# Transformer block with differential attention, gated pooling and squared-ReLU MLP

A Trainium2 kernel in Tile, and a series of changes to it. Each change is traced through the code, then its result is given.

The kernel runs one block over 512 tokens of width 1024, splitting most fp32 matmul operands into float32r `hi` and `lo` parts whose products TensorE sums in PSUM banks. It first projects v, derives the normalisation factors `rb` and `rcol`, and builds the rotary tables `cosR` and `sinR` by transposing `tk`. For each of eight heads, `qk` projects k (and q, which for head 0 is projected earlier into `q0`) and `rope` rotates both on VectorE, `attn` runs the two-map softmax over four query blocks, and `LAG` interleaves pooling and gate projections as fillers. After the output projection, `up` and `down` run the MLP in four quarters with a seven-product block scheme. Tiles share slots by tag, waits derived from tile accesses order engines and DMAs, and `after` adds issue-order edges.

## The inputs

The reference program's inputs, by name, type and shape:

~~~text
x: float32 [1, 512, 1024]
positions: int32 [1, 512]
norm_attn_g: float32 [1, 1024]
w_in: float32 [1, 1024, 5632]
lam_q1: float32 [1, 64]
lam_k1: float32 [1, 64]
lam_q2: float32 [1, 64]
lam_k2: float32 [1, 64]
subln_g: float32 [1, 128]
w_pool: float32 [1, 4, 128, 256]
pool_scale: float32 [1, 1024]
w_out: float32 [1, 1024, 1024]
norm_mlp_g: float32 [1, 1024]
w_up: float32 [1, 1024, 4096]
w_down: float32 [1, 4096, 1024]
final_norm_g: float32 [1024]
~~~

## The kernel

This version passes the check below.

~~~python
import math
from contextlib import ExitStack
import numpy as np
import concourse.bass as bass
import concourse.tile as tile
from concourse import mybir
from concourse._compat import with_exitstack
from concourse.masks import make_identity
F32 = mybir.dt.float32
F32R = mybir.dt.float32r
I32 = mybir.dt.int32
AF = mybir.ActivationFunctionType
ALU = mybir.AluOpType
AX = mybir.AxisListType
P = 128
S = 512
D = 1024
NK = D // P
H = 8
NT = S // P
EPS = 1e-6
LAM_INIT = 0.8 - 0.6 * math.exp(-0.3 * 0)
WINDOWS = (2, 4, 8, 16)
NEG = -3.0e38
MAGIC = 1.5 * 2.0**23
INV_FREQ = (1.0, 0.1939227432012558, 0.03760603070259094, 0.007292664609849453, 0.0014142135623842478,
            0.00027424818836152554, 5.3182957344688475e-05, 1.0313385246263351e-05)
def _pieces(v, n, bits=11):
    out = []
    for _ in range(n):
        e = math.floor(math.log2(abs(v)))
        q = 2.0 ** (e - bits + 1)
        p = math.floor(v / q) * q
        out.append(p)
        v -= p
    out.append(float(np.float32(v)))
    return out
SWAP = list(range(8, 16)) + list(range(0, 8)) + list(range(16, 32))
LAG = (2, 5, 7, 10, 12, 14, 15, 20)
@with_exitstack
def block_kernel(ctx, tc, xT, x_tok, gains, pos, consts, w_in, w_v, w_pool, w_out, w_up, w_dn, out):
    nc = tc.nc
    V, A, G, T = nc.vector, nc.scalar, nc.gpsimd, nc.tensor
    EXPLN = "natural_log_exp_and_others"
    def after(later, earlier):
        tc.add_manual_dep(
            later.ins, earlier.ins.name,
            mybir.DependencyInfo(mybir.DependencyClass.NoSync, mybir.DependencyReason.DATA), reason="issue order",
        )
    state = {}
    ctx1 = ExitStack()
    cp = ctx.enter_context(tc.tile_pool(name="cp", bufs=1))
    big = ctx.enter_context(tc.tile_pool(name="big", bufs=1))
    wp = ctx.enter_context(tc.tile_pool(name="wp", bufs=1))
    cf = ctx1.enter_context(tc.tile_pool(name="cf", bufs=1))
    tp = ctx1.enter_context(tc.tile_pool(name="tp", bufs=1))
    ps = ctx.enter_context(tc.tile_pool(name="ps", bufs=1, space=bass.MemoryType.PSUM))
    def bank(i, name):
        return ps.tile([P, S], F32, tag=f"b{i}", name=name)
    class Rot:
        def __init__(self, ids):
            self.ids, self.n = ids, 0
        def __call__(self, name):
            b = bank(self.ids[self.n % len(self.ids)], name)
            self.n += 1
            return b
    def B16(slot, dt, name):
        return big.tile([P, NK, S], dt, tag=f"s{slot}", name=name)
    def tmp(tag, name, shape=(P, S), dt=F32, bufs=2):
        return tp.tile(list(shape), dt, tag=tag, name=name, bufs=bufs)
    def f(ap):
        return ap.bitcast(F32)
    nraw, ctx1_open = [0], [1]
    def load_w(src, name, nsplit=1, parts=None):
        nraw[0] += 1
        third = nraw[0] % 3 == 0 and ctx1_open
        raw = (tp if third else wp).tile([P, 1024], F32, tag="wr3" if third else "wr", name=f"wr_{name}", bufs=1 if third else 2)
        if nsplit == 1:
            nc.sync.dma_start(out=raw, in_=src)
        else:
            w = 1024 // nsplit
            for i in range(nsplit)[parts or slice(None)]:
                nc.sync.dma_start(out=raw[:, i * w : (i + 1) * w], in_=src[:, i * w : (i + 1) * w])
        hi = wp.tile([P, 1024], F32R, tag="wh", name=f"wh_{name}", bufs=4)
        lo = wp.tile([P, 1024], F32R, tag="wl", name=f"wl_{name}", bufs=4)
        return raw, hi, lo
    def split_w(raw, hi, lo, sl=slice(0, 1024), eng=None):
        ins = A.copy(out=hi[:, sl], in_=raw[:, sl])
        (eng or G).tensor_tensor(out=lo[:, sl], in0=raw[:, sl], in1=f(hi)[:, sl], op=ALU.subtract)
        return ins
    def get_w(src, name, eng=None):
        raw, hi, lo = load_w(src, name)
        if eng == "dma":
            A.copy(out=hi, in_=raw)
            A.mul(out=lo, in_=f(hi), mul=-1.0)
            G.dma_start(out=lo, in_=src, accum_op=ALU.add)
        else:
            split_w(raw, hi, lo, eng=eng)
        return hi, lo
    def mm3(acc, hi, lo, rh, rl):
        for k in range(NK):
            c = slice(k * P, (k + 1) * P)
            T.matmul(acc, lhsT=hi[:, c], rhs=rh[:, k, :], start=k == 0, stop=False)
            T.matmul(acc, lhsT=hi[:, c], rhs=rl[k], start=False, stop=False)
        for k in range(NK):
            c = slice(k * P, (k + 1) * P)
            T.matmul(acc, lhsT=lo[:, c], rhs=rh[:, k, :], start=False, stop=k == NK - 1)
    con = cp.tile([P, 57], F32, name="con")
    g1c, g2c, gfc, pscc = (con[:, 8 * i : 8 * i + 8] for i in range(4))
    gt0 = tmp("g", "gx0", (P, 4, S), bufs=1)
    for i in range(2):
        nc.scalar.dma_start(out=gt0[:, 0, i * 256 : i * 256 + 256], in_=xT[0, :, i * 256 : i * 256 + 256])
    A.preload_act_table_set(EXPLN)
    nc.sync.dma_start(out=g1c, in_=consts[:, 0:8])
    wv0 = load_w(w_v[0, 0], "v0_0", 2, slice(0, 1))
    invc = con[:, 32:40]
    rcc = con[:, 40:56]
    subc = con[:, 56:57]
    posi = cf.tile([P, NT], I32, name="posi")
    xh = B16(0, F32R, "xh")
    xls = [big.tile([P, 4, S], F32R, tag=f"s1{i}", name=f"xl{i}") for i in "ab"]
    xl = [xls[k // 4][:, k % 4, :] for k in range(NK)]
    ident = cp.tile([P, P], F32, name="ident")
    make_identity(nc, ident)
    onesr = cp.tile([P, P], F32R, name="onesr")
    ones = f(onesr)
    G.memset(ones, 1.0)
    eps = cp.tile([P, 1], F32, name="eps")
    G.memset(eps, EPS)
    mask = cf.tile([P, S], F32, name="mask")
    G.memset(mask, 0.0)
    G.affine_select(
        out=mask[:, 384:512], in_=mask[:, 384:512], pattern=[[-1, P]],
        compare_op=ALU.is_ge, fill=NEG, base=0, channel_multiplier=1,
    )
    warm = bank(7, "warm")
    for _ in range(8):
        T.matmul(warm[:, :P], lhsT=ones, rhs=ones, start=True, stop=True)
    ssx = tmp("y", "ssx", bufs=1)
    vh = B16(2, F32R, "vh")
    vl = B16(3, F32R, "vl")
    rcol = cf.tile([P, NT, 2], F32, name="rcol")
    rb = cf.tile([P, S], F32, name="rb")
    def xprep(k):
        xt = gt0[:, k % 4, :]
        if k:
            state["x"] = nc.sync.dma_start(out=xt, in_=xT[k])
        for sl in (slice(0, 512),) if k else (slice(0, 256), slice(256, 512)):
            A.activation(out=xh[:, k, sl], in_=xt[:, sl], func=AF.Copy, scale=g1c[:, k : k + 1])
            V.scalar_tensor_tensor(
                out=xl[k][:, sl], in0=xt[:, sl], scalar=g1c[:, k : k + 1], in1=f(xh)[:, k, sl],
                op0=ALU.mult, op1=ALU.subtract,
            )
    def xsquare(k):
        xt = gt0[:, k % 4, :]
        if k == 0:
            ins = A.activation(out=ssx, in_=xt, func=AF.Square)
        else:
            sq = tmp("sq", f"sq{k}")
            ins = A.activation(out=sq, in_=xt, func=AF.Square)
            G.tensor_tensor(out=ssx, in0=ssx, in1=sq, op=ALU.add)
        return ins
    def rsqrt(dst, src, t, n):
        A.activation(out=dst, in_=src, func=AF.Ln, scale=1.0 / n, bias=eps)
        A.activation(out=dst, in_=dst, func=AF.Exp, scale=-0.5)
        A.activation(out=t, in_=dst, func=AF.Square, scale=1.0 / math.sqrt(n))
        V.scalar_tensor_tensor(out=t, in0=src, scalar=n * EPS, in1=t, op0=ALU.add, op1=ALU.mult)
        V.scalar_tensor_tensor(out=dst, in0=t, scalar=-3.0, in1=dst, op0=ALU.add, op1=ALU.mult)
    def q0_step(k):
        c = slice(k * P, (k + 1) * P)
        hi, lo = wq0[1:]
        T.matmul(q0, lhsT=hi[:, c], rhs=xh[:, k, :], start=k == 0, stop=False)
        T.matmul(q0, lhsT=hi[:, c], rhs=xl[k], start=False, stop=False)
        T.matmul(q0, lhsT=lo[:, c], rhs=xh[:, k, :], start=False, stop=k == NK - 1)
    q0 = bank(7, "q0")
    for n in range(2):
        accs = [bank((0, 1, 2, 3, 4, 5, 6, 0)[4 * n + t], f"v{n}_{t}") for t in range(NT)]
        for kk in range(4):
            if n == 0:
                xprep(2 * kk)
            if n == 0 and kk == 0:
                raw, hi, lo = wv0
                nc.sync.dma_start(out=raw[:, 512:], in_=w_v[0, 0, :, 512:])
            else:
                raw, hi, lo = load_w(w_v[n, kk], f"v{n}_{kk}", 2 if n == 0 else 1)
            for k2 in range(2):
                if n == 0 and k2 == 1:
                    xprep(2 * kk + 1)
                sl = slice(k2 * 512, k2 * 512 + 512)
                split = split_w(raw, hi, lo, sl, eng=V)
                k = 2 * kk + k2
                for t in range(NT):
                    tsl = slice(t * P, t * P + P)
                    T.matmul(accs[t], lhsT=xh[:, k, tsl], rhs=hi[:, sl], start=k == 0, stop=False)
                    T.matmul(accs[t], lhsT=xh[:, k, tsl], rhs=lo[:, sl], start=False, stop=False)
                    T.matmul(accs[t], lhsT=xl[k][:, tsl], rhs=hi[:, sl], start=False, stop=k == NK - 1)
                if n == 0:
                    after(xsquare(k), split)
                    if k > 3:
                        q0_step(k - 4)
            if n == 0 and kk == 1:
                wq0 = load_w(w_in[0], "q0", 2)
            if n == 0 and 0 < kk < 3:
                i = kk - 1
                split_w(*wq0, slice(i * 512, i * 512 + 512), eng=V)
        if n == 0:
            for k in range(4, NK):
                q0_step(k)
            pr = bank(4, "pr")
            T.matmul(pr, lhsT=ones, rhs=ssx, start=True, stop=True)
            rsqrt(rb, pr, tmp("sq", "nt1"), D)
            A.mul(out=rb, in_=rb, mul=-0.5)
            pc = bank(5, "pc")
            for t in range(NT):
                T.matmul(pc[:, 2 * t : 2 * t + 2], lhsT=ssx[:, t * P : t * P + P], rhs=ones[:, 0:2], start=True, stop=True)
            rct = cf.tile([P, NT, 2], F32, name="rct")
            rsqrt(rcol, pc[:, 0:8].rearrange("p (a b) -> p a b", a=NT), rct, D)
            A.mul(out=rcol, in_=rcol, mul=-0.5)
        for t in range(NT):
            vd = [v_[:, 4 * n : 4 * n + 4, t * P : t * P + P] for v_ in (vh, f(vh), vl)]
            av = accs[t].rearrange("p (h d) -> p h d", h=4)
            A.activation(out=vd[0], in_=av, func=AF.Copy, scale=rcol[:, t, 0:1])
            V.scalar_tensor_tensor(
                out=vd[2], in0=av, scalar=rcol[:, t, 0:1], in1=vd[1],
                op0=ALU.mult, op1=ALU.subtract,
            )
    lamv = tmp("pa", "lamv", (P, 4, 64), bufs=1)
    after(nc.sync.dma_start(out=con[:, 8:], in_=consts[:, 8:57]), state["x"])
    after(nc.sync.dma_start(out=lamv.rearrange("p a d -> p (a d)"), in_=consts[:, 57:]), state["x"])
    after(nc.sync.dma_start(out=posi, in_=pos), state["x"])
    lpr = tmp("pb", "lpr", (P, 2, 64), bufs=1)
    V.tensor_tensor(out=lpr, in0=lamv[:, 0:2, :], in1=lamv[:, 2:4, :], op=ALU.mult)
    lsum = cf.tile([P, 2], F32, name="lsum")
    V.reduce_sum(out=lsum, in_=lpr, axis=AX.X)
    A.activation(out=lsum, in_=lsum, func=AF.Exp)
    lvec = cf.tile([P, 1], F32, name="lvec")
    V.tensor_tensor(out=lvec, in0=lsum[:, 1:2], in1=lsum[:, 0:1], op=ALU.subtract)
    V.tensor_scalar(out=lvec, in0=lvec, scalar1=-LAM_INIT, scalar2=None, op0=ALU.add)
    V.tensor_scalar(out=subc, in0=subc, scalar1=-0.5 * (1.0 - LAM_INIT), scalar2=None, op0=ALU.mult)
    sh = [P, NT, 8]
    posf = cf.tile([P, NT], F32, name="posf")
    V.tensor_copy(out=posf, in_=posi)
    r_ = cf.tile(sh, F32, name="r_")
    k_ = cf.tile(sh, F32, name="k_")
    kh_ = cf.tile(sh, F32, name="kh_")
    V.tensor_tensor(
        out=r_, in0=posf.rearrange("p (t o) -> p t o", o=1).to_broadcast(sh),
        in1=invc.rearrange("p (o f) -> p o f", o=1).to_broadcast(sh), op=ALU.mult,
    )
    def rnd(dst, src, scale):
        V.tensor_scalar(out=dst, in0=src, scalar1=scale, scalar2=MAGIC, op0=ALU.mult, op1=ALU.add)
        V.tensor_scalar(out=dst, in0=dst, scalar1=-MAGIC, scalar2=None, op0=ALU.add)
    def submul(kk, c):
        V.scalar_tensor_tensor(out=r_, in0=kk, scalar=-c, in1=r_, op0=ALU.mult, op1=ALU.add)
    TP = 2.0 * math.pi
    rnd(k_, r_, 1.0 / (TP * 4096))
    rnd(kh_, k_, 1.0 / 512)
    V.tensor_scalar(out=kh_, in0=kh_, scalar1=512.0, scalar2=None, op0=ALU.mult)
    V.tensor_tensor(out=k_, in0=k_, in1=kh_, op=ALU.subtract)
    for c in _pieces(TP * 4096, 3):
        submul(kh_, c)
        submul(k_, c)
    rnd(k_, r_, 1.0 / TP)
    for c in _pieces(TP, 2):
        submul(k_, c)
    arg = cf.tile([P, 2, NT, 8], F32, name="arg")
    V.tensor_scalar(out=k_, in0=r_, scalar1=-1.0, scalar2=math.pi, op0=ALU.mult, op1=ALU.add)
    V.tensor_tensor(out=kh_, in0=r_, in1=k_, op=ALU.min)
    V.tensor_scalar(out=k_, in0=r_, scalar1=-1.0, scalar2=-math.pi, op0=ALU.mult, op1=ALU.add)
    V.tensor_tensor(out=arg[:, 1], in0=kh_, in1=k_, op=ALU.max)
    V.tensor_scalar(out=k_, in0=r_, scalar1=-1.0, scalar2=None, op0=ALU.mult)
    V.tensor_tensor(out=k_, in0=k_, in1=r_, op=ALU.max)
    V.tensor_scalar(out=arg[:, 0], in0=k_, scalar1=-1.0, scalar2=math.pi / 2, op0=ALU.mult, op1=ALU.add)
    sn = A.activation(out=arg, in_=arg, func=AF.Sin)
    after(A.preload_act_table_set(EXPLN), sn)
    tabs = []
    for i, fill in ((0, 1.0), (1, 0.0)):
        tk = tmp("q1", f"rt{i}", (P, NT, 2, 8, 8))
        G.memset(tk, fill)
        for c in range(2):
            for x_ in range(2):
                sc = -1.0 if (i == 1 and x_ == 0) else 1.0
                V.tensor_scalar(out=tk[:, :, c, x_, :], in0=arg[:, i], scalar1=sc, scalar2=None, op0=ALU.mult)
        pt = bank((3, 2)[i], f"pt{i}")
        for t in range(NT):
            T.transpose(out=pt[:, t * P : t * P + P], in_=tk[:, t].rearrange("p c x f -> p (c x f)"), identity=ident)
        tab = cf.tile([P, S], F32, name=f"tab{i}")
        V.tensor_tensor(out=tab, in0=pt, in1=rb, op=ALU.mult)
        tabs.append(tab)
    cosR, sinR = tabs
    acc = Rot((0, 1, 2))
    sbk = Rot((3, 4))
    tbk = Rot((5, 6))
    obk = Rot((7,))
    mh, ml = vh, vl
    wt_all = big.tile([P, 2, NT, S], F32R, tag="s4", name="wt")
    def rope(acc_, name):
        q1 = tmp("q1", f"q1{name}")
        V.tensor_tensor(out=q1, in0=acc_, in1=cosR, op=ALU.mult)
        sw = tmp("sw", f"sw{name}")
        V.stream_shuffle(out=sw, in_=acc_, mask=SWAP)
        V.tensor_tensor(out=sw, in0=sw, in1=sinR, op=ALU.mult)
        V.tensor_tensor(out=q1, in0=q1, in1=sw, op=ALU.add)
        return q1
    def proj(m, name, eng=None):
        hi, lo = get_w(w_in[m], name, eng)
        a_ = acc(name)
        mm3(a_, hi, lo, xh, xl)
        return a_
    lo_, hi_ = slice(0, 64), slice(64, 128)
    kzs = [cf.tile([P, 2, S], F32R, name=f"kz{i}") for i in range(2)]
    for kz in kzs:
        G.memset(f(kz)[hi_, 0, :], 0.0)
        G.memset(f(kz)[lo_, 1, :], 0.0)
    def qk(h):
        qs = tp.tile([P, 2, S], F32R, tag="qs", name=f"qs{h}", bufs=2)
        ks = tp.tile([P, 2, S], F32R, tag="ks", name=f"ks{h}", bufs=2)
        kz = kzs[h % 2]
        q = rope(proj(h, f"q{h}", V) if h else q0, f"q{h}")
        for c, own, oth in ((0, lo_, hi_), (1, hi_, lo_)):
            A.copy(out=qs[own, c, :], in_=q[own])
            V.tensor_tensor(out=qs[oth, c, :], in0=q[own], in1=f(qs)[own, c, :], op=ALU.subtract)
        k = rope(proj(8 + h, f"k{h}", V), f"k{h}")
        for c, own, oth in ((0, lo_, hi_), (1, hi_, lo_)):
            A.copy(out=kz[own, c, :], in_=k[own])
        for c, own, oth in ((0, lo_, hi_), (1, hi_, lo_)):
            A.copy(out=ks[oth, c, :], in_=f(kz)[own, c, :])
            V.tensor_tensor(out=ks[own, c, :], in0=k[own], in1=f(kz)[own, c, :], op=ALU.subtract)
        return qs, ks, kz
    def attn(h, qs, ks, kz):
        wt = wt_all
        for i in range(NT):
            N = (i + 1) * P
            qsl = slice(i * P, i * P + P)
            pr = tmp(f"p{i}", f"p{h}_{i}", (P, 2, N), bufs=1)
            st = tmp("st", f"st{h}_{i}", (P, 6), bufs=3)
            for c in range(2):
                s_ = sbk(f"s{h}_{i}_{c}")
                T.matmul(s_[:, :N], lhsT=qs[:, c, qsl], rhs=ks[:, c, :N], start=True, stop=False)
                T.matmul(s_[:, :N], lhsT=qs[:, c, qsl], rhs=kz[:, c, :N], start=False, stop=True)
                V.tensor_tensor_reduce(
                    out=pr[:, c, :N], in0=s_[:, :N], in1=mask[:, S - N :], scale=-0.125, scalar=-NEG,
                    op0=ALU.add, op1=ALU.min, accum_out=st[:, c : c + 1],
                )
                A.activation(out=pr[:, c, :N], in_=pr[:, c, :N], func=AF.Exp, scale=-1.0,
                             bias=st[:, c : c + 1], accum_out=st[:, 2 + c : 3 + c])
            V.reciprocal(out=st[:, 4:6], in_=st[:, 2:4])
            V.tensor_scalar(out=st[:, 5:6], in0=st[:, 5:6], scalar1=lvec, scalar2=None, op0=ALU.mult)
            A.activation(out=pr[:, 1, :N], in_=pr[:, 1, :N], func=AF.Copy, scale=st[:, 5:6])
            V.scalar_tensor_tensor(out=pr[:, 0, :N], in0=pr[:, 0, :N], scalar=st[:, 4:5], in1=pr[:, 1, :N],
                                   op0=ALU.mult, op1=ALU.add)
            t_ = tbk(f"t{h}_{i}")
            for j in range(i + 1):
                T.transpose(out=t_[:, j * P : j * P + P], in_=pr[:, 0, j * P : j * P + P], identity=ident)
            tv = t_[:, :N].rearrange("p (j q) -> p j q", q=P)
            A.copy(out=wt[:, 0, : i + 1, qsl], in_=tv)
            V.tensor_tensor(out=wt[:, 1, : i + 1, qsl], in0=tv, in1=f(wt)[:, 0, : i + 1, qsl], op=ALU.subtract)
        o_ = obk(f"o{h}")
        n = 0
        for vv, ww in ((vh, 0), (vl, 0), (vh, 1)):
            for j in range(NT):
                T.matmul(o_[:, j * P :], lhsT=vv[:, h, j * P : j * P + P], rhs=wt[:, ww, j, j * P :], start=n == 0, stop=n == 11,
                         skip_group_check=True)
                n += 1
        o = tmp("o", f"o{h}", bufs=2)
        A.copy(out=o, in_=o_)
        sqh = tmp("sqh", f"sqh{h}", dt=F32R, bufs=1)
        A.activation(out=sqh, in_=o_, func=AF.Square)
        sql = tmp("y", f"sql{h}", dt=F32R, bufs=1)
        sq = tmp("sq", f"sqo{h}")
        (V if h == H - 1 else G).tensor_tensor(out=sq, in0=o, in1=o, op=ALU.mult)
        (V if h == H - 1 else G).tensor_tensor(out=sql, in0=sq, in1=f(sqh), op=ALU.subtract)
        ss = obk(f"ss{h}")
        T.matmul(ss, lhsT=onesr, rhs=sqh, start=True, stop=False)
        T.matmul(ss, lhsT=onesr, rhs=sql, start=False, stop=True)
        y = tmp("y", f"y{h}", bufs=1)
        rsqrt(y, ss, sq, P)
        if h == H - 1:
            return o, y
        V.scalar_tensor_tensor(out=o, in0=o, scalar=subc, in1=y, op0=ALU.mult, op1=ALU.mult)
        return o, None
    def pool(g):
        w = WINDOWS[g]
        a_ = proj(24 + g, f"u{g}", "dma")
        pad = tmp("u", f"u{g}", (P, 16 + S), bufs=1)
        G.memset(pad[:, :16], 0.0)
        u = pad[:, 16:]
        V.tensor_tensor(out=u, in0=a_, in1=rb, op=ALU.mult)
        bufs_ = [tmp("pa", f"pa{g}", (P, 16 + S), bufs=1), tmp("pb", f"pb{g}", (P, 16 + S), bufs=1)]
        for b_ in bufs_[:g]:
            G.memset(b_[:, :16], 0.0)
        cur, s_ = pad, 1
        n = 0
        while s_ < w:
            nxt = bufs_[n % 2]
            G.tensor_tensor(out=nxt[:, 16:], in0=cur[:, 16:], in1=cur[:, 16 - s_ : 16 + S - s_], op=ALU.add)
            cur, s_, n = nxt, 2 * s_, n + 1
        win = cur[:, 16:]
        d = bufs_[n % 2][:, 16:]
        V.scalar_tensor_tensor(out=d, in0=win, scalar=1.0 / w, in1=u, op0=ALU.mult, op1=ALU.subtract)
        V.tensor_tensor(out=d[:, :w], in0=win[:, :w], in1=rcc[:, :w], op=ALU.mult)
        V.tensor_tensor(out=d[:, :w], in0=d[:, :w], in1=u[:, :w], op=ALU.subtract)
        dh = tmp("dh", f"dh{g}", dt=F32R, bufs=1)
        dl = tmp("dl", f"dl{g}", dt=F32R, bufs=1)
        A.copy(out=dh, in_=d)
        V.tensor_tensor(out=dl, in0=d, in1=f(dh), op=ALU.subtract)
        wr = tmp("wpr", f"wpr{g}", (P, 256), bufs=1)
        after(nc.sync.dma_start(out=wr, in_=w_pool[:, g, :]), state["x"])
        wph = wt_all[:, 0, 2, 0:256]
        wpl = wt_all[:, 1, 2, 0:256]
        A.copy(out=wph, in_=wr)
        V.tensor_tensor(out=wpl, in0=wr, in1=f(wph), op=ALU.subtract)
        return dh, dl, wph, wpl
    def gate(m, name, dst):
        a_ = proj(m, name, "dma")
        V.tensor_tensor(out=dst, in0=a_, in1=rb, op=ALU.mult)
    def merge(h, sg, a, sa, sp, dh, dl, wph, wpl):
        a, y = a
        if y is not None:
            V.scalar_tensor_tensor(out=a, in0=a, scalar=subc, in1=sa, op0=ALU.mult, op1=ALU.mult)
            V.tensor_tensor(out=a, in0=a, in1=y, op=ALU.mult)
        else:
            G.tensor_tensor(out=a, in0=a, in1=sa, op=ALU.mult)
        p_ = acc(f"pp{h}")
        c = slice((h % 2) * P, (h % 2) * P + P)
        first_ = T.matmul(p_, lhsT=wph[:, c], rhs=dh, start=True, stop=False)
        if h > 3:
            after(first_, sg)
        T.matmul(p_, lhsT=wph[:, c], rhs=dl, start=False, stop=False)
        T.matmul(p_, lhsT=wpl[:, c], rhs=dh, start=False, stop=True)
        V.scalar_tensor_tensor(out=sp, in0=p_, scalar=pscc[:, h : h + 1], in1=sp, op0=ALU.mult, op1=ALU.mult)
        V.tensor_tensor(out=a, in0=a, in1=sp, op=ALU.add)
        A.copy(out=mh[:, h, :], in_=a)
        V.tensor_tensor(out=ml[:, h, :], in0=a, in1=f(mh)[:, h, :], op=ALU.subtract)
    def filler_list():
        for g in range(4):
            def p_(g=g):
                state["gt", g] = tmp("g", f"g{g}", (P, 4, S), bufs=1)
                state["p", g] = pool(g)
            yield p_
            for i in range(4):
                h = 2 * g + i // 2
                def g_(g=g, i=i, h=h):
                    gate((28, 36)[i % 2] + h, ("ga", "gp")[i % 2] + str(h), state["gt", g][:, i])
                    if i == 3:
                        gt = state["gt", g]
                        sg = A.activation(out=gt, in_=gt, func=AF.Sigmoid)
                        after(A.preload_act_table_set(EXPLN), sg)
                        state["sg", g] = sg
                yield g_
    fillers = list(filler_list())
    nf = 0
    outs = {}
    cur = qk(0)
    for h in range(H):
        outs[h] = attn(h, *cur)
        cur = qk(h + 1) if h < H - 1 else None
        while nf < LAG[h]:
            fillers[nf]()
            nf += 1
            if nf % 5 == 0:
                g = nf // 5 - 1
                gt = state["gt", g]
                for i in range(2):
                    merge(2 * g + i, state["sg", g], outs[2 * g + i], gt[:, 2 * i], gt[:, 2 * i + 1], *state["p", g])
    ctx1.close()
    ctx1_open.clear()
    bk = ctx.enter_context(tc.tile_pool(name="bk", bufs=1, reuse_waits="tile"))
    HS = S // 2
    A11, A12, A22, A21, S1, S2, S3, S4 = range(8)
    x1 = big.tile([P, NT, D], F32, tag="s0", name="x1")
    def zf(name, dt=F32R):
        return bk.tile([P, 2, 4, HS], dt, tag="zf", name=name, bufs=4)
    hw = zf("hw", F32)
    h2 = zf("h2", F32).rearrange("p a b c -> p a (b c)")
    h2f = zf("h2f", F32)
    gab = [big.tile([P, j, 2, 4, HS], F32R, tag=t_, name=f"gab{j}") for j, t_ in ((1, "s1a"), (2, "s4"))]
    gss = [big.tile([P, 2, 2, 4, HS], F32R, tag=f"s{i}", name=f"gss{i}") for i in (2, 3)]
    gf = {}
    for form, g_, j in ((A11, gab[0], 0), (A12, gab[1], 0), (A22, gab[1], 1), (S1, gss[0], 0), (S2, gss[0], 1), (S3, gss[1], 0), (S4, gss[1], 1)):
        gf[form] = (g_[:, j, 0], g_[:, j, 1])
    rawz = bk.tile([P, 5, 4, HS], F32, name="rawz")
    R = [rawz[:, i] for i in range(5)]
    st = cp.tile([P, NT, 8], F32, name="st2")
    def gain(g, i):
        nc.sync.dma_start(out=g, in_=gains[i])
        return g, A.mul(out=g, in_=g, mul=-0.5)
    def square(t, n, junk):
        A.activation(out=junk, in_=x1[:, t, n * 512 : n * 512 + 512], func=AF.Square, accum_out=st[:, t, n : n + 1])
    def row_early(t, n):
        V.tensor_scalar(out=st[:, t, 2:3], in0=st[:, t, n : n + 1], scalar1=1.0 / D, scalar2=EPS, op0=ALU.mult, op1=ALU.add)
        V.tensor_scalar(out=st[:, t, 3:4], in0=st[:, t, n : n + 1], scalar1=D * EPS, scalar2=None, op0=ALU.add)
    def row_scale(t, n):
        src, r, u = (st[:, t, i : i + 1] for i in (n, 4, 5))
        A.activation(out=r, in_=src, func=AF.Ln, scale=1.0 / D, bias=st[:, t, 2:3])
        A.activation(out=r, in_=r, func=AF.Exp, scale=-0.5)
        state["rows"] = A.activation(out=u, in_=r, func=AF.Square, scale=1.0 / math.sqrt(D))
        V.scalar_tensor_tensor(out=u, in0=src, scalar=st[:, t, 3:4], in1=u, op0=ALU.add, op1=ALU.mult)
        V.scalar_tensor_tensor(out=r, in0=u, scalar=-3.0, in1=r, op0=ALU.add, op1=ALU.mult)
        return r
    def mm_rows(a_, t, k, w, start, stop):
        hi, lo = w
        sl, tsl = slice((k % 2) * 512, (k % 2) * 512 + 512), slice(t * P, t * P + P)
        T.matmul(a_, lhsT=mh[:, k, tsl], rhs=hi[:, sl], start=start, stop=False)
        T.matmul(a_, lhsT=mh[:, k, tsl], rhs=lo[:, sl], start=False, stop=False)
        T.matmul(a_, lhsT=ml[:, k, tsl], rhs=hi[:, sl], start=False, stop=stop)
    def x1_add(t, n, a_):
        xs = x1[:, t, n * 512 : n * 512 + 512]
        V.tensor_tensor(out=xs, in0=a_, in1=xs, op=ALU.add)
        square(t, n, R[t][:, 0:2, :].rearrange("p a t -> p (a t)"))
    def forms_h2(forms, x):
        w, u, a11, a12 = (h_[:, i, :, x] for h_ in (hw, h2f) for i in range(2))
        for form in forms:
            ins = None
            if form in (S2, S4):
                ins = V.scalar_tensor_tensor(out=w, in0=w, scalar=-1.0, in1=a11 if form == S2 else a12, op0=ALU.mult, op1=ALU.subtract)
            elif form == S3:
                ins = V.tensor_tensor(out=u, in0=a11, in1=u, op=ALU.subtract)
            if form in (S3, S4):
                after(ins, state[form - 1])
            hi, lo = (g_[:, :, x] for g_ in gf[form])
            A.copy(out=hi, in_=u if form == S3 else w)
            state[form] = V.tensor_tensor(out=lo, in0=u if form == S3 else w, in1=f(hi), op=ALU.subtract)
    po = [bank(t, f"po0_{t}") for t in range(NT)]
    for kk in range(4):
        w = get_w(w_out[0, kk], f"o0_{kk}", V if kk % 2 else "dma")
        for k in (2 * kk, 2 * kk + 1):
            for t in range(NT):
                mm_rows(po[t], t, k, w, k == 0, k == NK - 1)
    for t in range(NT):
        nc.sync.dma_start(out=x1[:, t, :], in_=x_tok[t])
    for t in range(NT):
        x1_add(t, 0, po[t])
        row_early(t, 0)
    g2b, _ = gain(R[4].rearrange("p b c -> p (b c)"), 0)
    ws = [get_w(w_out[1, kk], f"o1_{kk}", V) for kk in range(4)]
    for t in range(NT):
        a_ = bank(4 + t, f"po1_{t}")
        for k in range(NK):
            mm_rows(a_, t, k, ws[k // 2], k == 0, k == NK - 1)
        x1_add(t, 1, a_)
        V.scalar_tensor_tensor(out=h2[:, t % 2], in0=x1[:, t, :], scalar=row_scale(t, 1), in1=g2b, op0=ALU.mult, op1=ALU.mult)
        pv = []
        for b in range(2):
            pt = bank((t % 2) * 2 + b, f"h2T{t}_{b}")
            for j in range(4):
                k = 4 * b + j
                state["h2T"] = T.transpose(out=pt[:, j * P : j * P + P], in_=h2[:, t % 2, k * P : k * P + P], identity=ident)
            pv.append(pt.rearrange("p (j q) -> p j q", q=P))
        sl = slice((t % 2) * P, (t % 2) * P + P)
        if t > 1:
            A.copy(out=hw[:, 1, :, sl], in_=pv[0])
            V.tensor_tensor(out=hw[:, 0, :, sl], in0=pv[1], in1=hw[:, 1, :, sl], op=ALU.subtract)
            forms_h2((S1, S2), sl)
        if t == 3:
            forms_h2((S3,), slice(0, HS))
        for b in range(t // 2, 2):
            hi, lo = (gab[b][:, t // 2, i, :, sl] for i in range(2))
            A.copy(out=hi, in_=pv[b])
            part = V.tensor_tensor(out=lo, in0=pv[b], in1=f(hi), op=ALU.subtract)
            if t == 3:
                after(part, state[S3])
            if t < 2:
                A.copy(out=h2f[:, b, :, sl], in_=pv[b])
    acc = Rot((4, 5, 6, 7, 0, 1))
    m2 = [bank(2 + a, f"dm2_{a}") for a in range(2)]
    nparts = [2]
    first = []
    zform, zhi = {}, {}
    def weights(src, q, nm, order):
        def raw(b, tag="wr", pool=wp):
            if b == 2:
                both = big.tile([P, 2, 1024], F32, tag="s1b", name=f"wr21_{nm}{q}")
                tiles = [both[:, c] for c in range(2)]
            else:
                tiles = [pool.tile([P, 1024], F32, tag=tag, name=f"{tag}_{nm}{b}_{q}_{c}", bufs=2) for c in range(2)]
            if b is not None:
                for c in range(2):
                    nc.sync.dma_start(out=tiles[c], in_=src[q, b, c])
            return tiles
        def plus(tiles, b):
            return [G.dma_start(out=tiles[c], in_=src[q, b, c], accum_op=ALU.add) for c in range(2)]
        def parts(rs, b, hold=None, add=None):
            third = nparts[0] % 3 == 2
            nparts[0] += 1
            out_ = []
            for c in range(2):
                hi, lo = (
                    (bk if third else wp).tile([P, 1024], F32R, tag=t_ + "b" * third, name=f"{t_}_{nm}{b}_{q}_{c}", bufs=2 if third else 4)
                    for t_ in ("wh", "wl")
                )
                if add is None:
                    cast = split_w(rs[c], hi, lo, eng=V)
                else:
                    cast = A.copy(out=hi, in_=rs[c])
                    A.mul(out=lo, in_=f(hi), mul=-1.0)
                    G.dma_start(out=lo, in_=src[q, add, c], accum_op=ALU.add)
                if hold:
                    after(cast, hold)
                out_.append((hi, lo))
            return out_
        early = nm == "u" and q == 0
        r11, al, ga = raw(0), raw(1, "wal", bk), raw(None, "wga", bk)
        for c in range(2):
            if early:
                nc.sync.dma_start(out=ga[c], in_=src[q, 0, c])
            else:
                V.tensor_tensor(out=ga[c], in0=r11[c], in1=al[c], op=ALU.add)
        if early:
            plus(ga, 1)
            plus(al, 3)
        for n, form in enumerate(order):
            if form == A11:
                yield parts(r11, "b11", zhi[q, S1] if nm == "d" and q else None)
            elif form == A12:
                yield parts(raw(2), "b21", zhi[q, A11] if nm == "d" and q else None)
            elif form == S4:
                yield parts(raw(3), "b22", None, 3 if nm == "d" and q == 3 else None)
            elif form == S3:
                yield parts(al, "t3", first[-1])
            else:
                w = parts(ga, f"t{form}", state["rows"] if form == S1 and early else None if form == S1 else first[-1])
                if form != A22:
                    adds = plus(ga, {S1: 3, S2: 2}[form])
                if form == S1 and not early:
                    for i in plus(al, 3):
                        after(i, adds[1])
                yield w
    def halves(r):
        return [r[:, 2 * i : 2 * i + 2, :] for i in range(2)]
    def bank_view(pa):
        return [pa[i].rearrange("p (a t) -> p a t", a=2) for i in range(2)]
    def zsplit(q, form, r):
        z = zform[form] = zf(f"z{form}_{q}")
        hi = zhi[q, form] = A.copy(out=z[:, 0], in_=r)
        if q == 0 and form == A11:
            after(hi, state[S4])
        V.tensor_tensor(out=z[:, 1], in0=r, in1=f(z[:, 0]), op=ALU.subtract)
    def sub(o, x, y, neg=False):
        o, x, y = (R[i] for i in (o, x, y))
        if neg:
            V.scalar_tensor_tensor(out=o, in0=x, scalar=-1.0, in1=y, op0=ALU.mult, op1=ALU.subtract)
        else:
            V.tensor_tensor(out=o, in0=x, in1=y, op=ALU.subtract)
    def up(q):
        W = weights(w_up, q, "u", (A11, A12, S1, S2, S3, A22, S4) if q == 0 else (A11, S1, S2, S3, A22, A12, S4))
        def product(form, name, onto=None):
            w, pa = next(W), onto or [acc(f"u{name}{q}_{i}") for i in range(2)]
            rh, rl = gf[form]
            first.append(None)
            for i in range(2):
                hi, lo = w[i]
                for p in range(2):
                    a_ = pa[i][:, p * HS : p * HS + HS]
                    for k in range(4):
                        c = slice((p * 4 + k) * P, (p * 4 + k) * P + P)
                        m = T.matmul(a_, lhsT=hi[:, c], rhs=rh[:, k, :], start=p + k == 0 and onto is None, stop=False, skip_group_check=True)
                        first[-1] = first[-1] or m
                        T.matmul(a_, lhsT=hi[:, c], rhs=rl[:, k, :], start=False, stop=False, skip_group_check=True)
                    for k in range(4):
                        c = slice((p * 4 + k) * P, (p * 4 + k) * P + P)
                        m = T.matmul(a_, lhsT=lo[:, c], rhs=rh[:, k, :], start=False, stop=k == 3, skip_group_check=True)
                        if q == 0 and form == A11 and i + p == 2 and k == 0:
                            after(m, state["h2T"])
            if form == A22:
                state["m4"] = m
            elif form == S4:
                after(first[-1], state["m4"])
            return pa
        def keep(pa, r):
            for a_, r_ in zip(bank_view(pa), halves(r)):
                A.copy(out=r_, in_=a_)
        def join(pa, r):
            for a_, r_ in zip(bank_view(pa), halves(r)):
                V.tensor_tensor(out=r_, in0=a_, in1=r_, op=ALU.add)
        def z_of(r, sign, pa=None):
            for i, r_ in enumerate(halves(r)):
                A.activation(out=r_, in_=bank_view(pa)[i] if pa else r_, func=AF.Relu, scale=sign)
                ins = A.activation(out=r_, in_=r_, func=AF.Square)
            return ins
        ma = product(A11, "m1")
        keep(ma, R[0])
        if q == 0:
            forms_h2((S4,), slice(0, HS))
        def first_block():
            join(product(A12, "m2"), R[0])
            z_of(R[0], 1.0)
            if q > 0:
                zsplit(q, A11, R[0])
        if q == 0:
            first_block()
        mc = product(S1, "m5")
        keep(mc, R[2])
        product(S2, "m6", onto=ma)
        keep(ma, R[1])
        product(S3, "m7", onto=ma)
        join(ma, R[2])
        z_of(R[2], -1.0)
        product(A22, "m4", onto=ma)
        if q == 0:
            zsplit(q, A11, R[0])
        zhi["z21"] = z_of(R[3], 1.0, ma)
        sub(4, 2, 3)
        zsplit(q, S1, R[4])
        if q > 0:
            first_block()
        product(S4, "m3", onto=mc)
        join(mc, R[1])
        z_of(R[1], -1.0)
        zsplit(q, A12, R[1])
        sub(4, 4, 0, neg=True)
        zsplit(q, S2, R[4])
        sub(1, 4, 1, neg=True)
        zsplit(q, S4, R[1])
        sub(0, 0, 3)
        zsplit(q, S3, R[0])
        zsplit(q, A22, R[2])
    def down(q):
        W = weights(w_dn, q, "d", ((S1, A11) if q else (A11, S1)) + (A12, S2, S4, S3, A22))
        last = q == 3
        def mms(a_, form, w, a, cols, start):
            m_ = None
            for p in range(4):
                hi, lo = w[p // 2]
                sl, tsl = slice((p % 2) * 512 + cols[0], (p % 2) * 512 + cols[1]), slice(a * P, a * P + P)
                zh, zl = (zform[form][:, i, p, tsl] for i in range(2))
                m = T.matmul(a_, lhsT=zh, rhs=hi[:, sl], start=p == 0 and start, stop=False, skip_group_check=True)
                m_ = m_ or m
                T.matmul(a_, lhsT=zl, rhs=hi[:, sl], start=False, stop=False, skip_group_check=True)
                end = T.matmul(a_, lhsT=zh, rhs=lo[:, sl], start=False, stop=p == 3, skip_group_check=True)
            return m_, end
        def product(form, name, onto=None):
            w, pa = next(W), onto or [acc(f"d{name}{q}_{a}") for a in range(2)]
            first.append(None)
            for a in range(2):
                m, _ = mms(pa[a], form, w, a, (0, 512), onto is None or onto is m2 and q == 0)
                first[-1] = first[-1] or m
            return pa
        def to_x1(pa, r, n):
            for a in range(2):
                xs = x1[:, 2 * r + a, n * 512 : n * 512 + 512]
                V.tensor_tensor(out=xs, in0=xs, in1=pa[a], op=(ALU.add, ALU.subtract)[n])
        def complete(r, n):
            if last:
                for t in (2 * r, 2 * r + 1):
                    square(t, n, junk)
                    row_early(t, n)
                    xs, gs = x1[:, t, n * 512 : n * 512 + 512], gfb[:, n * 512 : n * 512 + 512]
                    V.tensor_tensor(out=xs, in0=xs, in1=gs, op=ALU.mult)
        for form in (S1, A11) if q else (A11, S1):
            if form == S1:
                mc = product(S1, "m5")
                to_x1(mc, 1, 1)
            else:
                ma = product(A11, "m1")
                to_x1(ma, 0, 0)
        product(A12, "m2", onto=m2)
        if last:
            after(gmul, first[-1])
            to_x1(m2, 0, 0)
        complete(0, 0)
        product(S2, "m6", onto=ma)
        to_x1(ma, 0, 1)
        product(S4, "m3", onto=mc)
        to_x1(mc, 0, 1)
        if last:
            for t in (0, 1):
                square(t, 1, junk)
                finish(t, 1)
        product(S3, "m7", onto=ma)
        to_x1(ma, 1, 1)
        if not last:
            product(A22, "m4", onto=ma)
            to_x1(ma, 1, 0)
            return
        xs = x1[:, 3, 256:512]
        V.tensor_tensor(out=xs, in0=xs, in1=ma[1][:, 256:], op=ALU.add)
        complete(1, 1)
        w, scales = next(W), []
        for a, c0, c1 in ((0, 0, 512), (1, 0, 256), (1, 256, 512)):
            t, a_ = 2 + a, acc("dm4b")[:, :256] if c0 else ma[a][:, c0:c1]
            begin, end = mms(a_, A22, w, a, (c0, c1), c0 > 0)
            if a:
                after(begin, before)
            before = end
            xs = x1[:, t, c0:c1]
            ev = V.tensor_tensor(out=xs, in0=a_, in1=xs, op=ALU.add)
            to = 6 if c1 == 256 else 0
            sq_ = A.activation(out=junk[:, c0:c1], in_=xs, func=AF.Square, accum_out=st[:, t, to : to + 1])
            if c1 == 256:
                after(sq_, state["rows"])
                V.tensor_tensor(out=st[:, t, 1:2], in0=st[:, t, 1:2], in1=st[:, t, 6:7], op=ALU.add)
                row_early(t, 1)
            else:
                scales.append(row_scale(t, 0))
        finish(2, 0, r=scales[0], hold=(state["rows"], ev))
        finish(3, 0, True, r=scales[1])
    junk = R[3][:, 0:2, :].rearrange("p a t -> p (a t)")
    def finish(t, n, end=False, r=None, hold=None):
        r = row_scale(t, n) if r is None else r
        for i in (1 - n, n):
            xs, gs = x1[:, t, i * 512 : i * 512 + 512], gfb[:, i * 512 : i * 512 + 512]
            if i != n:
                ins = A.activation(out=xs, in_=xs, func=AF.Copy, scale=r)
            else:
                ins = V.scalar_tensor_tensor(out=xs, in0=xs, scalar=r, in1=gs, op0=ALU.mult, op1=ALU.mult)
            if hold:
                after(ins, hold[i == n])
            (nc.scalar if end and i != n else nc.sync).dma_start(out=out[t, :, i * 512 : i * 512 + 512], in_=xs)
    for q in range(4):
        up(q)
        if q == 3:
            gfb, gmul = gain(big.tile([P, D], F32, tag="s4", name="gfb"), 1)
        down(q)
def kernel(x, positions, norm_attn_g, w_in, lam_q1, lam_k1, lam_q2, lam_k2, subln_g,
           w_pool, pool_scale, w_out, norm_mlp_g, w_up, w_down, final_norm_g):
    import concourse.bacc as bacc
    from concourse.bass_utils import run_bass_kernel_spmd
    a = np.asarray
    c = np.ascontiguousarray
    def col(v):
        return c(a(v).reshape(-1, P).T)
    def mtiles(w):
        k, m = w.shape
        return c(w.reshape(k // P, P, m // P, P).transpose(2, 1, 0, 3).reshape(m // P, P, k))
    w_in0 = a(w_in)[0]
    inv = np.array(INV_FREQ, np.float32)
    lam4 = np.stack([a(lam_q1)[0], a(lam_q2)[0], a(lam_k1)[0], a(lam_k2)[0]])
    wd = a(w_down)[0].reshape(4, 2, 2, 2, P, 2, 512).transpose(0, 3, 5, 1, 4, 2, 6).reshape(4, 4, 2, P, 1024)
    wu = a(w_up)[0].reshape(2, 4, P, 4, 2, 2, 2, P).transpose(3, 0, 6, 4, 2, 5, 1, 7).reshape(4, 4, 2, P, 1024)
    con = np.concatenate(
        [col(a(v).reshape(-1)) for v in (norm_attn_g, norm_mlp_g, final_norm_g, pool_scale)]
        + [np.broadcast_to(v.astype(np.float32), (P, v.size)) for v in (
            inv, np.float32(1) / np.arange(1, 17, dtype=np.float32))]
        + [col(a(subln_g)[0]), np.broadcast_to(lam4.reshape(-1), (P, lam4.size))], axis=1)
    arrays = {
        "xT": c(a(x)[0].T.reshape(NK, P, S)),
        "x_tok": c(a(x)[0].reshape(NT, P, D)),
        "gains": c(np.stack([np.broadcast_to(a(v).reshape(-1), (P, D)) for v in (norm_mlp_g, final_norm_g)])),
        "pos": c(a(positions)[0].reshape(NT, P).T),
        "consts": c(con),
        "w_in": mtiles(w_in0),
        "w_v": c(w_in0[:, 2048:3072].reshape(4, 2, P, 2, 512).transpose(3, 0, 2, 1, 4).reshape(2, 4, P, 1024)),
        "w_pool": c(a(w_pool)[0].transpose(1, 0, 2)),
        "w_out": c(a(w_out)[0].reshape(4, 2, P, 2, 512).transpose(3, 0, 2, 1, 4).reshape(2, 4, P, 1024)),
        "w_up": c(wu),
        "w_dn": c(wd),
    }
    nc = bacc.Bacc("TRN2", target_bir_lowering=False, num_devices=1)
    args = [
        nc.dram_tensor(n, v.shape, mybir.dt.from_np(v.dtype), kind="ExternalInput").ap()
        for n, v in arrays.items()
    ]
    args.append(nc.dram_tensor("out", (NT, P, D), F32, kind="ExternalOutput").ap())
    with tile.TileContext(nc, schedule_with_timeline_sim=True) as tc:
        block_kernel(tc, *args)
    r = run_bass_kernel_spmd(nc, [arrays], core_ids=[0])
    return c(r.results[0]["out"].reshape(S, D))[None]
~~~

## The check

Each version is built for the chip and then run in the instruction-level simulator with its race detector on. The run must end, and the outputs must be finite and agree with the reference within bounds. A version can fail by a data race (a PSUM bank conflict among them), a semaphore race, a deadlock, NaN or inf, wrong values, a read of memory that it has not written, or a refusal by the build. The simulator fills memory that was never written with NaN and refuses most reads of bytes that still belong to an earlier tile. Tile gives a tile its slot at its first write; tiles of one tag take their slots in the order in which the code first writes them, while other ready work may be reordered; a deadlock over slots is found when the kernel is built.

## Change 1, to the kernel above

~~~diff
--- before.py
+++ after.py
@@ -298,9 +298,9 @@
         q1 = tmp("q1", f"q1{name}")
         V.tensor_tensor(out=q1, in0=acc_, in1=cosR, op=ALU.mult)
         sw = tmp("sw", f"sw{name}")
-        V.stream_shuffle(out=sw, in_=acc_, mask=SWAP)
-        V.tensor_tensor(out=sw, in0=sw, in1=sinR, op=ALU.mult)
-        V.tensor_tensor(out=q1, in0=q1, in1=sw, op=ALU.add)
+        V.tensor_tensor(out=sw, in0=acc_, in1=sinR, op=ALU.mult)
+        for i in (0, 4):
+            G.dma_start(out=q1[i:P:8, :], in_=sw[4 - i : P : 8, :], accum_op=ALU.add)
         return q1
     def proj(m, name, eng=None):
         hi, lo = get_w(w_in[m], name, eng)
~~~

In `rope`, the change drops the `stream_shuffle`, multiplies `acc_` by `sinR` in place of the swapped rows, and adds `sw` into `q1` by two accumulating DMAs over every eighth partition, four rows apart. Two things are to be checked: whether the rows `i` and `4 - i` join each rotary row to its partner, and whether the signs in `sinR` suit a product taken before the move.

`tk` has shape `(P, NT, 2, 8, 8)` and is transposed as `p (c x f)`, so frequency f for `x_` stands on row 64c + 8·`x_` + f. Pair 0 is rows 0 and 8, and `SWAP` exchanges rows 0-7 with rows 8-15 accordingly. The DMA for `i` = 0 adds `sw` rows 4, 12, 20, ... into `q1` rows 0, 8, 16, ...; for `i` = 4 it adds rows 0, 8, 16, ... into rows 4, 12, 20, .... Row 0 takes frequency 4's product from row 4 and nothing from row 8. Rows 1-3 and 5-7 take no sine term at all.

The table line sets `sc` to -1.0 at `x_ == 0`, so rows 0-7 hold -sin and rows 8-15 hold +sin, which is the sign by destination row. Here the product is taken on the source row: `sw[8]` is +`acc_[8]`·sin, while row 0 needs that term negative. This second fault enters through the same adds, after the row choice has already sent the wrong product. `qk` builds `qs`, `ks` and `kz` from these rows, so every head's scores are wrong.

Verdict: it gives wrong values.

Result: the version gave wrong values.

~~~text
output 0 (1, 512, 1024): relative error 7.610e-01 (under 2e-2 is asked for); farthest at (0, 155, 253): -15.42129135131836 for 83.09856414794922
~~~

## Change 2, to the kernel above

~~~diff
--- before.py
+++ after.py
@@ -35,7 +35,6 @@
         v -= p
     out.append(float(np.float32(v)))
     return out
-SWAP = list(range(8, 16)) + list(range(0, 8)) + list(range(16, 32))
 LAG = (2, 5, 7, 10, 12, 14, 15, 20)
 @with_exitstack
 def block_kernel(ctx, tc, xT, x_tok, gains, pos, consts, w_in, w_v, w_pool, w_out, w_up, w_dn, out):
@@ -279,7 +278,7 @@
         G.memset(tk, fill)
         for c in range(2):
             for x_ in range(2):
-                sc = -1.0 if (i == 1 and x_ == 0) else 1.0
+                sc = -1.0 if (i == 1 and x_ == 1) else 1.0
                 V.tensor_scalar(out=tk[:, :, c, x_, :], in0=arg[:, i], scalar1=sc, scalar2=None, op0=ALU.mult)
         pt = bank((3, 2)[i], f"pt{i}")
         for t in range(NT):
@@ -298,9 +297,10 @@
         q1 = tmp("q1", f"q1{name}")
         V.tensor_tensor(out=q1, in0=acc_, in1=cosR, op=ALU.mult)
         sw = tmp("sw", f"sw{name}")
-        V.stream_shuffle(out=sw, in_=acc_, mask=SWAP)
-        V.tensor_tensor(out=sw, in0=sw, in1=sinR, op=ALU.mult)
-        V.tensor_tensor(out=q1, in0=q1, in1=sw, op=ALU.add)
+        V.tensor_tensor(out=sw, in0=acc_, in1=sinR, op=ALU.mult)
+        for x_ in range(2):
+            to, fro = (t_.rearrange("(c r) n -> c r n", c=2)[:, 8 * i : 8 * i + 8, :] for t_, i in ((q1, x_), (sw, 1 - x_)))
+            G.dma_start(out=to, in_=fro, accum_op=ALU.add)
         return q1
     def proj(m, name, eng=None):
         hi, lo = get_w(w_in[m], name, eng)
~~~

The change replaces the shuffle in `rope` with a product by `sinR` and two accumulating DMAs between eight-row blocks of `sw` and `q1`, and moves the minus sign in the sine table. Two things are to be checked: whether the `(c r) n -> c r n` views of `to` and `fro` address the intended partitions, and whether the sign on `x_ == 1` gives each destination row its correct term.

`q1` and `sw` are [128, 512] tiles. `rearrange("(c r) n -> c r n", c=2)` gives c a step of 64 rows, r a step of one row and n a step of one element, and the slice keeps eight values of r. One row is 512 elements, so eight r at step 512 over 512 n at step 1 collapse into one run of 8 × 512 = 4096 elements for each c, on both sides. The Trainium skill's page "DMA: Bandwidth & Descriptors" gives a contiguous run one descriptor and caps the inline add unit at 2048 elements. `G.dma_start(out=to, in_=fro, accum_op=ALU.add)` asks for twice that.

The same page takes an SBUF partition from dim 0 only, so r would walk along one partition's bytes. That second fault would act when bytes move, which comes after the build.

With `sc` = -1.0 at `x_ == 1`, `sw` rows 8-15 carry -sin into `q1` rows 0-7, and rows 0-7 carry +sin into rows 8-15, so the sign holds. The build refuses the DMA in the first `rope`, under `qk(0)`.

Verdict: the build refuses it.

Result: the version was refused by the build.

~~~text
AssertionError: dma_start(accum_op=add): each DMA descriptor would accumulate 4096 source elements, over the DGE compute engine's limit of 2048 (NEURON_ISA_TPB_DMA_MAX_CCE_ELEMENT); on TRN2 such a descriptor aborts, hangs or returns wrong sums. Pass max_dma_last_dim=8192 (bytes) or smaller to split the rows.
  line 856, in kernel: block_kernel(tc, *args)
  line 454, in block_kernel: cur = qk(0)
  line 319, in qk: q = rope(proj(h, f"q{h}", V) if h else q0, f"q{h}")
  line 303, in rope: G.dma_start(out=to, in_=fro, accum_op=ALU.add)
~~~

## Change 3, to the kernel above

~~~diff
--- before.py
+++ after.py
@@ -279,8 +279,8 @@
         G.memset(tk, fill)
         for c in range(2):
             for x_ in range(2):
-                sc = -1.0 if (i == 1 and x_ == 0) else 1.0
-                V.tensor_scalar(out=tk[:, :, c, x_, :], in0=arg[:, i], scalar1=sc, scalar2=None, op0=ALU.mult)
+                sc = -1.0 if (i == 1 and x_ == 1) else 1.0
+                V.tensor_scalar(out=tk[:, :, c, :, 4 * x_], in0=arg[:, i], scalar1=sc, scalar2=None, op0=ALU.mult)
         pt = bank((3, 2)[i], f"pt{i}")
         for t in range(NT):
             T.transpose(out=pt[:, t * P : t * P + P], in_=tk[:, t].rearrange("p c x f -> p (c x f)"), identity=ident)
@@ -298,9 +298,9 @@
         q1 = tmp("q1", f"q1{name}")
         V.tensor_tensor(out=q1, in0=acc_, in1=cosR, op=ALU.mult)
         sw = tmp("sw", f"sw{name}")
-        V.stream_shuffle(out=sw, in_=acc_, mask=SWAP)
-        V.tensor_tensor(out=sw, in0=sw, in1=sinR, op=ALU.mult)
-        V.tensor_tensor(out=q1, in0=q1, in1=sw, op=ALU.add)
+        V.tensor_tensor(out=sw, in0=acc_, in1=sinR, op=ALU.mult)
+        for i in (0, 4):
+            G.dma_start(out=q1[i:P:8, :], in_=sw[4 - i : P : 8, :], accum_op=ALU.add)
         return q1
     def proj(m, name, eng=None):
         hi, lo = get_w(w_in[m], name, eng)
~~~

The change writes the rotary tables to every fourth row, moves the sine's minus sign, and replaces the shuffle in `rope` with accumulating DMAs between rows four apart. Two things are to be checked: whether the projected rows in `acc_` carry the rotary pairs where `tk[:, :, c, :, 4 * x_]` puts their angles, and whether each `G.dma_start` adds the partner's product with the right sign.

`mtiles(w_in0)` keeps columns in order, and `mm3` puts column j of a 128-column block on row j of `acc_`. The kernel's table line `tk[:, :, c, x_, :]` and its `SWAP` give the pairing of those rows: pair f is rows f and f + 8 of each 64. The diff leaves `w_in0` alone. `tk[:, :, c, :, 4 * x_]` runs the frequency along the fourth axis, so angle f lands on row 64c + 8f + 4·`x_`. Frequency 1 sits on rows 8 and 12, while projected pair 1 is on rows 1 and 9. Rows 1-3 and 5-7 keep the memset's cosine 1 and sine 0, and rows 16, 20, ..., 60, which carry no rotary pair, are turned.

The DMAs form `acc_[8f]`·cos - `acc_[8f+4]`·sin on row 8f and `acc_[8f+4]`·cos + `acc_[8f]`·sin on row 8f + 4, because -1.0 now stands at `x_ == 1`. Those signs suit a pair on rows 8f and 8f + 4. In `acc_` these rows are no pair: row 0 receives row 4 and never row 8. Both q and k enter `attn` wrongly rotated, so the output is wrong.

Verdict: it gives wrong values.

Result: the version gave wrong values.

~~~text
output 0 (1, 512, 1024): relative error 9.649e-01 (under 2e-2 is asked for); farthest at (0, 270, 658): -83.7861557006836 for 34.67640686035156
~~~

## Change 4, to the kernel above

~~~diff
--- before.py
+++ after.py
@@ -35,7 +35,6 @@
         v -= p
     out.append(float(np.float32(v)))
     return out
-SWAP = list(range(8, 16)) + list(range(0, 8)) + list(range(16, 32))
 LAG = (2, 5, 7, 10, 12, 14, 15, 20)
 @with_exitstack
 def block_kernel(ctx, tc, xT, x_tok, gains, pos, consts, w_in, w_v, w_pool, w_out, w_up, w_dn, out):
@@ -279,7 +278,7 @@
         G.memset(tk, fill)
         for c in range(2):
             for x_ in range(2):
-                sc = -1.0 if (i == 1 and x_ == 0) else 1.0
+                sc = -1.0 if (i == 1 and x_ == 1) else 1.0
                 V.tensor_scalar(out=tk[:, :, c, x_, :], in0=arg[:, i], scalar1=sc, scalar2=None, op0=ALU.mult)
         pt = bank((3, 2)[i], f"pt{i}")
         for t in range(NT):
@@ -298,9 +297,9 @@
         q1 = tmp("q1", f"q1{name}")
         V.tensor_tensor(out=q1, in0=acc_, in1=cosR, op=ALU.mult)
         sw = tmp("sw", f"sw{name}")
-        V.stream_shuffle(out=sw, in_=acc_, mask=SWAP)
-        V.tensor_tensor(out=sw, in0=sw, in1=sinR, op=ALU.mult)
-        V.tensor_tensor(out=q1, in0=q1, in1=sw, op=ALU.add)
+        V.tensor_tensor(out=sw, in0=acc_, in1=sinR, op=ALU.mult)
+        for i in (0, 4):
+            G.dma_start(out=q1[i:P:8, :], in_=sw[4 - i : P : 8, :], accum_op=ALU.add)
         return q1
     def proj(m, name, eng=None):
         hi, lo = get_w(w_in[m], name, eng)
~~~

The change removes `SWAP`, moves the sine table's minus sign to `x_ == 1`, and replaces the shuffle in `rope` with accumulating DMAs from `sw` into `q1` between rows four apart. Two things are to be checked: whether the moved sign matches the row that each product leaves, and whether the DMA's row pairs are the rotary pairs that `w_in` and `tk` lay out.

`tk[:, :, c, x_, :]` puts frequency f on row 64c + 8·`x_` + f. With `sc` = -1.0 at `x_ == 1`, `sw` rows 0-7 hold +sin products and rows 8-15 hold -sin products. A product leaving row 8 + f for row f would carry the needed minus, and one leaving row f for row 8 + f the needed plus. The sign therefore fits a move between the two groups of eight.

`mtiles` keeps the columns of `w_in` in order, so the pairs in `acc_` are rows f and 8 + f, as in `tk`. The DMA for `i` = 0 takes rows 4 and 12 to rows 0 and 8; for `i` = 4 it takes rows 0 and 8 to rows 4 and 12. No add crosses from 8-15 to 0-7 or back. Row 0 receives +`acc_[4]`·sin of frequency 4, where it needs -`acc_[8]`·sin of frequency 0. Rows 1-3, 5-7, 9-11 and 13-15 are named by neither DMA and keep the cosine term alone. `qk` copies these rows into `qs`, `ks` and `kz`, so the scores of every head come from wrong rotations.

Verdict: it gives wrong values.

Result: the version gave wrong values.

~~~text
output 0 (1, 512, 1024): relative error 7.669e-01 (under 2e-2 is asked for); farthest at (0, 412, 305): 42.803897857666016 for -59.976890563964844
~~~

## Change 5, to the kernel above

~~~diff
--- before.py
+++ after.py
@@ -35,7 +35,7 @@
         v -= p
     out.append(float(np.float32(v)))
     return out
-SWAP = list(range(8, 16)) + list(range(0, 8)) + list(range(16, 32))
+ORDER = [p // 8 + 2 * (p % 8) if p % 4 == 0 else 16 + 6 * (p // 8) + p % 8 - 1 - p % 8 // 4 for p in range(64)]
 LAG = (2, 5, 7, 10, 12, 14, 15, 20)
 @with_exitstack
 def block_kernel(ctx, tc, xT, x_tok, gains, pos, consts, w_in, w_v, w_pool, w_out, w_up, w_dn, out):
@@ -279,7 +279,7 @@
         G.memset(tk, fill)
         for c in range(2):
             for x_ in range(2):
-                sc = -1.0 if (i == 1 and x_ == 0) else 1.0
+                sc = -1.0 if (i == 1 and x_ == 1) else 1.0
                 V.tensor_scalar(out=tk[:, :, c, x_, :], in0=arg[:, i], scalar1=sc, scalar2=None, op0=ALU.mult)
         pt = bank((3, 2)[i], f"pt{i}")
         for t in range(NT):
@@ -298,9 +298,9 @@
         q1 = tmp("q1", f"q1{name}")
         V.tensor_tensor(out=q1, in0=acc_, in1=cosR, op=ALU.mult)
         sw = tmp("sw", f"sw{name}")
-        V.stream_shuffle(out=sw, in_=acc_, mask=SWAP)
-        V.tensor_tensor(out=sw, in0=sw, in1=sinR, op=ALU.mult)
-        V.tensor_tensor(out=q1, in0=q1, in1=sw, op=ALU.add)
+        V.tensor_tensor(out=sw, in0=acc_, in1=sinR, op=ALU.mult)
+        for i in (0, 4):
+            G.dma_start(out=q1[i:P:8, :], in_=sw[4 - i : P : 8, :], accum_op=ALU.add)
         return q1
     def proj(m, name, eng=None):
         hi, lo = get_w(w_in[m], name, eng)
@@ -823,7 +823,8 @@
     def mtiles(w):
         k, m = w.shape
         return c(w.reshape(k // P, P, m // P, P).transpose(2, 1, 0, 3).reshape(m // P, P, k))
-    w_in0 = a(w_in)[0]
+    w_in0 = a(w_in)[0].copy()
+    w_in0[:, :2048] = w_in0[:, :2048].reshape(D, 32, 64)[:, :, ORDER].reshape(D, 2048)
     inv = np.array(INV_FREQ, np.float32)
     lam4 = np.stack([a(lam_q1)[0], a(lam_q2)[0], a(lam_k1)[0], a(lam_k2)[0]])
     wd = a(w_down)[0].reshape(4, 2, 2, 2, P, 2, 512).transpose(0, 3, 5, 1, 4, 2, 6).reshape(4, 4, 2, P, 1024)
~~~

The change permutes the q and k columns of `w_in0` by `ORDER`, moves the sine's minus sign, and replaces the shuffle in `rope` with accumulating DMAs between rows four apart. Two things are to be checked: whether `ORDER` places both members of each rotary pair on rows that the DMAs join, and whether the rows of `tk` hold the angles for the permuted rows.

For p = 8f, `ORDER` gives f; for p = 8f + 4 it gives f + 2·4 = f + 8. New columns 0 and 4 are old columns 0 and 8, new 8 and 12 are old 1 and 9, and so on to 56 and 60 for old 7 and 15. Old columns 16-63 fill the other 48 places once each. The DMAs join rows 8f and 8f + 4, so each joins the two members of one pair.

`tk[:, :, c, x_, :]` still writes frequency f to row 64c + 8·`x_` + f, that is, rows 0-15 of each 64. Row 4, the second member of pair 0, is multiplied by frequency 4 with a plus sign, and row 0 receives that product where it needs frequency 0 with a minus. Row 8, the first member of pair 1, has frequency 0 and -sin. Rows 16, 20, ..., 60, which hold pairs 2 to 7, keep the memset's cosine 1 and sine 0 and are not rotated. Rows 1-3, which hold old columns 16-18, are scaled by cosines. q and k are both wrong, and so are the scores in `attn`.

Verdict: it gives wrong values.

Result: the version gave wrong values.

~~~text
output 0 (1, 512, 1024): relative error 9.494e-01 (under 2e-2 is asked for); farthest at (0, 274, 352): 28.472900390625 for -86.08014678955078
~~~

## Change 6, to the kernel above

~~~diff
--- before.py
+++ after.py
@@ -35,7 +35,7 @@
         v -= p
     out.append(float(np.float32(v)))
     return out
-SWAP = list(range(8, 16)) + list(range(0, 8)) + list(range(16, 32))
+ORDER = [p // 8 + 2 * (p % 8) if p % 4 == 0 else 16 + 6 * (p // 8) + p % 8 - 1 - p % 8 // 4 for p in range(64)]
 LAG = (2, 5, 7, 10, 12, 14, 15, 20)
 @with_exitstack
 def block_kernel(ctx, tc, xT, x_tok, gains, pos, consts, w_in, w_v, w_pool, w_out, w_up, w_dn, out):
@@ -279,8 +279,8 @@
         G.memset(tk, fill)
         for c in range(2):
             for x_ in range(2):
-                sc = -1.0 if (i == 1 and x_ == 0) else 1.0
-                V.tensor_scalar(out=tk[:, :, c, x_, :], in0=arg[:, i], scalar1=sc, scalar2=None, op0=ALU.mult)
+                sc = -1.0 if (i == 1 and x_ == 1) else 1.0
+                V.tensor_scalar(out=tk[:, :, c, :, 4 * x_], in0=arg[:, i], scalar1=sc, scalar2=None, op0=ALU.mult)
         pt = bank((3, 2)[i], f"pt{i}")
         for t in range(NT):
             T.transpose(out=pt[:, t * P : t * P + P], in_=tk[:, t].rearrange("p c x f -> p (c x f)"), identity=ident)
@@ -298,9 +298,9 @@
         q1 = tmp("q1", f"q1{name}")
         V.tensor_tensor(out=q1, in0=acc_, in1=cosR, op=ALU.mult)
         sw = tmp("sw", f"sw{name}")
-        V.stream_shuffle(out=sw, in_=acc_, mask=SWAP)
-        V.tensor_tensor(out=sw, in0=sw, in1=sinR, op=ALU.mult)
-        V.tensor_tensor(out=q1, in0=q1, in1=sw, op=ALU.add)
+        V.tensor_tensor(out=sw, in0=acc_, in1=sinR, op=ALU.mult)
+        for i in (0, 4):
+            G.dma_start(out=q1[i:P:8, :], in_=sw[4 - i : P : 8, :], accum_op=ALU.add)
         return q1
     def proj(m, name, eng=None):
         hi, lo = get_w(w_in[m], name, eng)
@@ -823,7 +823,8 @@
     def mtiles(w):
         k, m = w.shape
         return c(w.reshape(k // P, P, m // P, P).transpose(2, 1, 0, 3).reshape(m // P, P, k))
-    w_in0 = a(w_in)[0]
+    w_in0 = a(w_in)[0].copy()
+    w_in0[:, :2048] = w_in0[:, :2048].reshape(D, 32, 64)[:, :, ORDER].reshape(D, 2048)
     inv = np.array(INV_FREQ, np.float32)
     lam4 = np.stack([a(lam_q1)[0], a(lam_q2)[0], a(lam_k1)[0], a(lam_k2)[0]])
     wd = a(w_down)[0].reshape(4, 2, 2, 2, P, 2, 512).transpose(0, 3, 5, 1, 4, 2, 6).reshape(4, 4, 2, P, 1024)
~~~

The change permutes the q and k columns of `w_in0` by `ORDER`, writes the rotary tables to every fourth row, and replaces the shuffle in `rope` with accumulating DMAs between rows four apart. Two things are to be checked: whether `ORDER`, `tk` and the DMA rows agree on every rotary pair and its sign, and whether both accumulations into `q1` land before `qk` reads it.

`ORDER[8f]` is f and `ORDER[8f+4]` is f + 8, and the other 48 places take 16-63 once each, so rows 8f and 8f + 4 of `acc_` hold pair f. The reshape `(D, 32, 64)` applies this to all q and k columns alike, keeps each half of a head together and leaves the score sum unchanged. `tk[:, :, c, :, 4 * x_]` writes angle f to rows 64c + 8f + 4·`x_`, with -sin on 8f + 4. Row 8f thus gets `acc_[8f]`·cos - `acc_[8f+4]`·sin, and row 8f + 4 gets its own cosine term plus `acc_[8f]`·sin. Other rows have cosine 1, sine 0 and no add.

VectorE writes `q1` and `sw`; both DMAs read `sw` and update `q1`; then `qk` reads it through `A.copy` and `V.tensor_tensor`. These are tracked accesses of one tile, so the readers wait for both DMAs' full counts, which the Trainium skill's page "DMA: Bandwidth & Descriptors" equates with landed data. The DMAs update rows 0 and 4 modulo 8, 16 rows each and disjoint, so neither loses the other's add. Each run is 512 elements, under that page's 2048.

Verdict: it passes the check.

Result: the version passed the check.
